# A change to a kernel

A Trainium2 kernel in Tile. Each change is traced through the code before it is run; then its result is given, and at the end why.

## The inputs

From the reference program:

~~~python
D_MODEL = 1024
BATCH = 1
SEQ = 512
DEPTH = 1
HEAD_DIM = 64
V_DIM = 2 * HEAD_DIM
N_HEADS = D_MODEL // V_DIM
D_QK = 2 * N_HEADS * HEAD_DIM
D_V = N_HEADS * V_DIM
D_CONV = D_MODEL
CONV_WIDTH = 31
D_FF = 4 * D_MODEL
N_BRANCH = 2
N_MOD = 6
ROPE_THETA = 10000.0
Q_BLOCK = 128
EPS = 1e-6
D_IN = 2 * D_CONV + 2 * D_QK + D_V + N_BRANCH * D_MODEL
kernel_name = "hybrid_conformer_diffattn_block"
_first_inputs = setup_inputs
_narrow_inputs = setup_inputs
~~~

The reference program's inputs, by name, type and shape:

~~~text
x: float32 [1, 512, 1024]
c: float32 [1, 1024]
w_ada: float32 [1, 1024, 6144]
b_ada: float32 [1, 6144]
pre_norm1: float32 [1, 1024]
post_norm1: float32 [1, 1024]
w_in: float32 [1, 1024, 7168]
conv_w: float32 [1, 31, 1024]
conv_b: float32 [1, 1024]
conv_ln_g: float32 [1, 1024]
conv_ln_b: float32 [1, 1024]
conv_w_out: float32 [1, 1024, 1024]
conv_b_out: float32 [1, 1024]
lambda_q1: float32 [1, 64]
lambda_k1: float32 [1, 64]
lambda_q2: float32 [1, 64]
lambda_k2: float32 [1, 64]
head_norm: float32 [1, 128]
w_o: float32 [1, 1024, 1024]
pre_norm2: float32 [1, 1024]
post_norm2: float32 [1, 1024]
w_ff1: float32 [1, 1024, 4096]
w_ff2: float32 [1, 4096, 1024]
~~~

## The kernel

This version passes the check below. Parts that the changes do not touch are left out, as marked.

~~~python
from contextlib import ExitStack
import numpy as np
import concourse.bass as bass
import concourse.tile as tile
from concourse import mybir
from concourse.masks import make_causal_mask, make_identity
from concourse._compat import with_exitstack
F32 = mybir.dt.float32
F32R = mybir.dt.float32r
BF16 = mybir.dt.bfloat16
AF = mybir.ActivationFunctionType
ALU = mybir.AluOpType
AX = mybir.AxisListType
P = 128
D = 1024
T = 512
KT = D // P
NTB = T // P
NH = 8
HD = 64
CW = 31
PAD = CW - 1
DFF = 4 * D
# ... lines 24 to 43 stand in the diff
        return ps.tile([P, T], F32, tag="pj", name=name, bufs=2)
    def ps_wide(name):
        return ps.tile([P, 2, T], F32, tag="s", name=name, bufs=2)
    def ps_t(name):
        return ps.tile([P, T], F32, tag="t", name=name)
    def ps_o(name):
        return ps.tile([P, T], F32, tag="o", name=name)
    p0_stack = ExitStack()
# ... lines 52 to 86 stand in the diff
        def at(ct, sl=slice(0, width)):
            i = ct // 2
            if pairs[i] is None:
                pairs[i] = planes.tile([P, 2, w], F32, tag=f"{slot}{i}", name=f"{name}{i}")
            return pairs[i][:, ct % 2, sl]
        def pair(i):
            at(2 * i)
            return pairs[i]
        at.pair = pair
# ... lines 96 to 105 stand in the diff
        n = nsplit[kind] = nsplit.get(kind, 0) + 1
        every = CFG.get("dma_" + kind, 0)
        if every == 1 or (every > 1 and n % every):
            nc.scalar.activation(r32(lo), raw, AF.Copy, scale=-1.0)
            nc.gpsimd.dma_start(r32(lo), raw, accum_op=ALU.add)
        else:
            nc.vector.tensor_tensor(r32(lo), raw, hi, ALU.subtract)
    def raw_tile(shape, name):
        return wp.tile(shape, F32, tag="raw", name=f"raw_{name}", bufs=CFG["raw"])
    def split_w(raw, shape, name, kind):
        hi = wp.tile(shape, F32, tag="hi", name=f"hi_{name}", bufs=CFG["hi"])
        lo = wp.tile(shape, F32, tag="lo", name=f"lo_{name}", bufs=CFG["lo"])
        sub_w(hi, lo, raw, kind)
        return hi, lo
    def w_cols(w, col, name, kind):
# ... lines 121 to 148 stand in the diff
    nc.scalar.activation(cs, pt[:, 0:8], AF.Silu)
    nc.vector.tensor_scalar(bada1, bada, 1.0, None, ALU.add)
    ssx = small("ssx", NTB)
# ... lines 152 to 161 stand in the diff
        raw = raw_tile([P, 2, nfirst * P], "f")
        rows = w_in[k * P:(k + 1) * P]
        nc.sync.dma_start(raw[:, 0], rows[:, 0:nfirst * P])
        nc.sync.dma_start(raw[:, 1], rows[:, D:D + nfirst * P])
        return split_w(raw, [P, 2, nfirst * P], "f", "first")
    for k0, nk in ((0, 1), (1, 1), (2, 2), (4, 2), (6, 2)):
        n = nk * P
        accs = []
        for i, base in enumerate((D, 0)):
            wa = p0.tile([P, KT, 2 * P], F32, tag="wa", name="wa", bufs=3)
            c0 = base + k0 * P
            nc.sync.dma_start(wa[:, :, 0:n], w_ada[:, c0:c0 + n].rearrange("(k p) c -> p k c", p=P))
            acc = p0.tile([P, 2 * P], F32, tag="acc", name="acc", bufs=4)
# ... lines 175 to 182 left out
        for j in range(nk):
            k = k0 + j
            po = ps_o("mod")
            for i in range(2):
                nc.tensor.matmul(po[:, i:i + 1], accs[i][1][:, j * P:(j + 1) * P], ones[:, 0:1], start=True, stop=True)
            nc.vector.scalar_tensor_tensor(s1[:, k:k + 1], po[:, 0:1], bada1[:, 8 + k:9 + k], pre1[:, k:k + 1], ALU.add, ALU.mult)
            nc.vector.tensor_scalar(sh1[:, k:k + 1], po[:, 1:2], bada[:, k:k + 1], None, ALU.add)
            pt = ps_t("xT")
            for tb in range(NTB):
                nc.tensor.transpose(pt[:, tb * P:(tb + 1) * P], x_sb[:, tb, k * P:(k + 1) * P], ident)
            h = plane("h")
            nc.scalar.activation(r32(HH(k)), pt, AF.Identity, bias=sh1[:, k:k + 1], scale=s1[:, k:k + 1])
            nc.scalar.activation(h, pt, AF.Identity, bias=sh1[:, k:k + 1], scale=s1[:, k:k + 1])
            nc.vector.tensor_tensor(r32(HL(k)), h, HH(k), ALU.subtract)
            hi, lo = firsts[j]
# ... lines 198 to 207 stand in the diff
    nc.vector.tensor_copy(cw, po[:, 0:KT * CW].rearrange("p (k c) -> p k c", c=CW))
    for i in range(KT // 2):
        nc.gpsimd.memset(U.pair(i)[:, :, 0:PAD], 0.0)
    lprod = p0.tile([P, 2, HD], F32, name="lprod")
    lsum = small("lsum", 2)
    nc.vector.tensor_tensor(lprod, lamv[:, 0:2], lamv[:, 2:4], ALU.mult)
    nc.vector.tensor_reduce(lsum, lprod, AX.X, ALU.add)
    lexp = small("lexp", 2)
    nc.scalar.activation(lexp, lsum, AF.Exp)
# ... lines 217 to 222 stand in the diff
            for j in range(CW):
                for ct in (c0, c0 + 1):
                    while not u_done[ct]:
                        yield
                    src = U(ct, slice(j, j + T))
                    wcol = cw[:, ct, j:j + 1]
                    if j == 0:
                        nc.scalar.activation(ACC(ct), src, AF.Identity, bias=conv_b[:, ct:ct + 1], scale=wcol)
# ... lines 231 to 286 stand in the diff
        A, B = slice(0, HD), slice(HD, P)
        if is_q:
            hi, lo = plane("qhi"), plane("qlo")
        else:
            hi, lo = plane("khi"), qk("lo")
        nc.scalar.copy(r32(hi), f)
        nc.vector.tensor_tensor(r32(lo), f, hi, ALU.subtract)
        t0, t1 = qk("t0"), qk("t1")
        other = lo if is_q else hi
        nc.sync.dma_start(t0[A], hi[A])
# ... lines 297 to 310 stand in the diff
            for i in range(2):
                sl = slice((b0 + i) * P, (b0 + i + 1) * P)
# ... lines 313 to 333 stand in the diff
                o = s[:, b, 0:n]
                nc.tensor.matmul(o, r32(qt[:, qs]), r32(kt[:, 0:n]), start=True, stop=False)
                nc.tensor.matmul(o, r32(qt[rows, qs]), r32(klo[rows, 0:n]), start=False, stop=False)
# ... lines 337 to 522 stand in the diff
            nc.vector.tensor_scalar(xn, X(2 * tb + i), rs, None, ALU.mult)
# ... lines 524 to 530 stand in the diff
                ct = 4 * i + q
                qs = slice(q * P, (q + 1) * P)
                nc.scalar.activation(r32(H2H(ct, tsl)), pt[:, qs], AF.Identity, bias=sh2[:, ct:ct + 1], scale=s2[:, ct:ct + 1])
                nc.vector.tensor_scalar(h[:, qs], pt[:, qs], s2[:, ct:ct + 1], sh2[:, ct:ct + 1], ALU.mult, ALU.add)
            for q in range(2):
# ... lines 536 to 553 stand in the diff
        if c < 16:
# ... lines 555 to 618 stand in the diff
def rope_tables():
    half = HD // 2
    inv = np.float32(10000.0) ** (-np.arange(0, HD, 2, dtype=np.float32) / np.float32(HD))
    ang = inv[:, None] * np.arange(T, dtype=np.float32)[None, :]
    cos, sin = np.cos(ang), np.sin(ang)
    return np.concatenate([cos] * 4), np.concatenate([-sin, sin] * 2)
def build(arrays):
    import concourse.bacc as _bacc
    nc = _bacc.Bacc("TRN2", target_bir_lowering=False, num_devices=1)
    io = {}
    for n, a in arrays.items():
        io[n.removeprefix("in_").removesuffix("_dram")] = nc.dram_tensor(
# ... lines 631 to 642 left out
~~~

## The check

Each version is built for the chip and then run in the instruction-level simulator with its race detector on. The run must end, and the outputs must be finite and agree with the reference within bounds. A version can fail by a data race, a semaphore race, a deadlock, NaN or inf, wrong values, a read of memory that it has not written, or a refusal by the build. The simulator fills memory that was never written with NaN and refuses most reads of bytes that still belong to an earlier tile. Tile gives a tile its slot at its first write; tiles of one tag take their slots in the order in which the code first writes them, while other ready work may be reordered; a deadlock over slots is found when the kernel is built.

## Change 1, to the kernel above

~~~diff
--- before.py
+++ after.py
@@ -24,20 +24,28 @@
 EPS = 1e-6
 LAM_INIT = 0.2
 NEG = -1e30
-CFG = dict(pump_u=4, pump_g=4, pump_r=3, dma_u=2, dma_g=2, dma_r=0, dma_p=1, dma_f1=0, dma_f2=0, raw=2, hi=3, lo=3, qk=13, vb=3, plane=5)
+CFG = dict(raw=3, hi=3, lo=3, ahead=1, araw=1, qk=12, vb=3, plane=5,
+           dma_u=2, dma_g=2, dma_r=0, dma_c=0, dma_o=0, dma_f1=0, dma_f2=0, dma_first=1,
+           r_u=0.7, r_g=0.7, r_p0=0.5, r_p=0.5, r_c=0.2,
+           d1=1.5, d2=1.3, d3=0.6, evac=50, tail=1, co_att=6, nsplit=2)
 def r32(ap):
     return ap.bitcast(F32R)
+def halves(n=2):
+    return [slice(i * T, (i + 1) * T) for i in range(n)]
 @with_exitstack
 def block_kernel(ctx, tc, io, out):
     nc = tc.nc
     w_in, w_ada = io["w_in"][0], io["w_ada"][0]
+    w_co, w_o, w_ff1, w_ff2 = io["conv_w_out"][0], io["w_o"][0], io["w_ff1"][0], io["w_ff2"][0]
+    x_src = io["x"][0].rearrange("(b p) d -> b p d", p=P)
+    out_v = out[0].rearrange("(b p) d -> b p d", p=P)
     const = ctx.enter_context(tc.tile_pool(name="const", bufs=1))
     planes = ctx.enter_context(tc.tile_pool(name="planes", bufs=1))
     wp = ctx.enter_context(tc.tile_pool(name="wp", bufs=1))
-    tmp = ctx.enter_context(tc.tile_pool(name="tmp", bufs=CFG["plane"]))
+    tmp = ctx.enter_context(tc.tile_pool(name="tmp", bufs=1))
     ps = ctx.enter_context(tc.tile_pool(name="ps", bufs=1, space=bass.MemoryType.PSUM))
     def plane(name):
-        return tmp.tile([P, T], F32, tag="plane", name=name)
+        return tmp.tile([P, T], F32, tag="plane", name=name, bufs=CFG["plane"])
     def small(name, n):
         return tmp.tile([P, n], F32, tag="small", name=name, bufs=16)
     def ps_proj(name):
@@ -52,35 +60,35 @@
     p0 = p0_stack.enter_context(tc.tile_pool(name="p0", bufs=1))
     pa = p0.tile([P, P], F32, name="pa")
     pb = p0.tile([P, P], F32, name="pb")
-    nc.sync.dma_start(pa[0:8], io["c"].rearrange("o (r c) -> (o r) c", c=P))
-    nc.sync.dma_start(pa[8:56], io["b_ada"].rearrange("o (r c) -> (o r) c", c=P))
-    nc.sync.dma_start(pa[56:64], io["pre_norm1"].rearrange("o (r c) -> (o r) c", c=P))
+    nc.scalar.dma_start(pa[0:8], io["c"].rearrange("o (r c) -> (o r) c", c=P))
+    nc.scalar.dma_start(pa[8:56], io["b_ada"].rearrange("o (r c) -> (o r) c", c=P))
+    nc.scalar.dma_start(pa[56:64], io["pre_norm1"].rearrange("o (r c) -> (o r) c", c=P))
+    x_sb = p0.tile([P, NTB, D], F32, name="x_sb")
+    for tb in range(NTB):
+        nc.sync.dma_start(x_sb[:, tb], x_src[tb])
     ident = const.tile([P, P], F32, name="ident")
     make_identity(nc, ident)
     ones = const.tile([P, P], F32, name="ones")
     nc.vector.memset(ones, 1.0)
-    identb = const.tile([P, P], BF16, name="identb")
-    nc.vector.tensor_copy(identb, ident)
-    maskf = p0.tile([P, P], F32, name="maskf")
-    make_causal_mask(nc, maskf, NEG)
-    maskb = const.tile([P, P], BF16, name="maskb")
-    nc.vector.tensor_copy(maskb, maskf)
+    onesd = const.tile([P, P], F32, name="onesd")
+    nc.vector.memset(onesd, 1.0 / D)
     mhalf = const.tile([P, 4], F32, name="mhalf")
     nc.vector.memset(mhalf, -0.5)
+    epsc = const.tile([P, 1], F32, name="epsc")
+    nc.vector.memset(epsc, EPS)
+    identb = const.tile([P, P], BF16, name="identb")
+    maskb = const.tile([P, P], BF16, name="maskb")
     pac = const.tile([P, 64], F32, name="pac")
-    pbc = const.tile([P, 41], F32, name="pbc")
+    pbc = const.tile([P, 57], F32, name="pbc")
     bada1 = const.tile([P, 48], F32, name="bada1")
     cw = const.tile([P, KT, CW], F32, name="cw")
-    s1 = const.tile([P, KT], F32, name="s1")
-    sh1 = const.tile([P, KT], F32, name="sh1")
-    s2 = const.tile([P, KT], F32, name="s2")
-    sh2 = const.tile([P, KT], F32, name="sh2")
     cs = const.tile([P, KT], F32, name="cs")
+    s1, sh1, s2, sh2, g1, g2 = (const.tile([P, KT], F32, name=n) for n in ("s1", "sh1", "s2", "sh2", "g1", "g2"))
     hnc = const.tile([P, 1], F32, name="hnc")
     neglam = const.tile([P, 1], F32, name="neglam")
     bada = pac[:, 8:56]
     pre1 = pac[:, 56:64]
-    conv_b, ln_g, ln_b, b_out, pre2 = (pbc[:, 8 * i:8 * i + 8] for i in range(5))
+    conv_b, ln_g, ln_b, b_out, pre2, post1, post2 = (pbc[:, 8 * i:8 * i + 8] for i in range(7))
     def group(slot, name, width=T):
         w = PAD + T if slot == "U" else T
         pairs = [None] * (KT // 2)
@@ -96,10 +104,9 @@
         return at
     U, ACC, GC, GA = group("U", "u", PAD + T), group("ACC", "acc"), group("GC", "gc"), group("GA", "ga")
     HH, HL = group("HH", "hh"), group("HL", "hl")
-    def rstd_of(dst, ss, scale, bias, n):
-        ms = small("ms", n)
-        nc.gpsimd.tensor_scalar(ms, ss, scale, bias, ALU.mult, ALU.add)
-        nc.gpsimd.tensor_tensor(dst, ms, mhalf[:, 0:n], ALU.pow)
+    def rstd_of(dst, ms):
+        nc.gpsimd.tensor_scalar(ms[:, 0:1], ms[:, 0:1], ms[:, 1:2] if ms.shape[1] == 2 else 0.0, EPS, ALU.add, ALU.add)
+        nc.gpsimd.tensor_tensor(dst, ms[:, 0:1], mhalf[:, 0:1], ALU.pow)
     nsplit = {}
     def sub_w(hi, lo, raw, kind):
         nc.scalar.copy(r32(hi), raw)
@@ -121,28 +128,66 @@
         raw = raw_tile([P, KT, P], name)
         nc.sync.dma_start(raw, w[:, col:col + P].rearrange("(k p) c -> p k c", p=P))
         return split_w(raw, [P, KT, P], name, kind)
+    def w_v(g, kk):
+        raw = raw_tile([P, 4, 2 * P], "v")
+        c0 = 4 * D + 2 * g * P
+        nc.sync.dma_start(raw, w_in[kk * T:(kk + 1) * T, c0:c0 + 2 * P].rearrange("(k p) c -> p k c", p=P))
+        return split_w(raw, [P, 4, 2 * P], "v", "r")
+    def w_rows(w, k, name, kind):
+        raw = raw_tile([P, D], name)
+        nc.sync.dma_start(raw, w[k * P:(k + 1) * P])
+        return split_w(raw, [P, D], name, kind)
+    w_specs, w_ready = [], []
+    def next_w():
+        while w_specs and len(w_ready) <= CFG["ahead"]:
+            fn, *args = w_specs.pop(0)
+            w_ready.append(fn(*args))
+        return w_ready.pop(0)
     def mm3(o, sh, sl, mh, ml, first, last):
         nc.tensor.matmul(o, r32(sh), r32(mh), start=first, stop=False)
         nc.tensor.matmul(o, r32(sh), r32(ml), start=False, stop=False)
         nc.tensor.matmul(o, r32(sl), r32(mh), start=False, stop=last)
-    def proj(w, col, mh, ml, o, name, kind):
-        hi, lo = w_cols(w, col, name, kind)
+    clk = dict(t=0.0, bg=0.0, rate=0.0, resume=0.0)
+    att_q, bg_q = [], []
+    def tick(dt):
+        clk["t"] += dt
+        clk["bg"] += dt * clk["rate"]
+        while bg_q and clk["bg"] >= 1.0:
+            clk["bg"] -= 1.0
+            if next(bg_q[0], "end") == "end":
+                bg_q.pop(0)
+        while att_q and clk["t"] >= clk["resume"]:
+            d = next(att_q[0], None)
+            if d is None:
+                att_q.pop(0)
+            else:
+                clk["resume"] = clk["t"] + d
+    def drain_att():
+        while att_q:
+            if next(att_q[0], None) is None:
+                att_q.pop(0)
+    def drain_bg(left=0):
+        while len(bg_q) > left:
+            if next(bg_q[0], "end") == "end":
+                bg_q.pop(0)
+    def proj(mh, ml, o):
+        hi, lo = next_w()
         for k in range(KT):
             mm3(o, hi[:, k], lo[:, k], mh(k), ml(k), k == 0, k == KT - 1)
-    x_sb = p0.tile([P, NTB, D], F32, name="x_sb")
-    x_src = io["x"][0].rearrange("(b p) d -> b p d", p=P)
-    for tb in range(NTB):
-        nc.sync.dma_start(x_sb[:, tb], x_src[tb])
+            tick(0.65)
+    nfirst = 3
+    for ct in range(nfirst, KT):
+        w_specs += [(w_cols, w_in, ct * P, "ua", "u"), (w_cols, w_in, D + ct * P, "ub", "u")]
+    for ct in range(KT):
+        w_specs += [(w_cols, w_in, 5 * D + ct * P, "gate", "g"), (w_cols, w_in, 6 * D + ct * P, "gate", "g")]
+    for g in range(NH // 2):
+        for c0 in (2 * D, 3 * D, 2 * D + T, 3 * D + T):
+            w_specs.append((w_cols, w_in, c0 + g * P, "qk", "r"))
+        w_specs += [(w_v, g, 0), (w_v, g, 1)]
+    for ct in range(KT):
+        w_specs.append((w_cols, w_co, ct * P, "co", "c"))
     cwr = p0.tile([CW, D], F32, name="cwr")
     lamv = p0.tile([P, 4, HD], F32, name="lamv")
-    def late_params():
-        for i, n in enumerate(("conv_b", "conv_ln_g", "conv_ln_b", "conv_b_out", "pre_norm2")):
-            nc.gpsimd.dma_start(pb[8 * i:8 * i + 8], io[n].rearrange("o (r c) -> (o r) c", c=P))
-        nc.gpsimd.dma_start(pb[40:41], io["head_norm"])
-        nc.gpsimd.dma_start(cwr, io["conv_w"][0])
-        for i, n in enumerate(("lambda_q1", "lambda_q2", "lambda_k1", "lambda_k2")):
-            nc.gpsimd.dma_start(lamv[:, i], io[n][0].partition_broadcast(P))
-    late_params()
     pt = ps_t("pa_t")
     nc.tensor.transpose(pt[:, 0:64], pa[0:64], ident[0:64, 0:64])
     nc.vector.tensor_copy(pac, pt[:, 0:64])
@@ -152,10 +197,9 @@
     rsx = small("rsx", NTB)
     for tb in range(NTB):
         junk = p0.tile([P, D], F32, tag="junk", name="junk")
-        nc.scalar.activation(junk, x_sb[:, tb], AF.Square, accum_out=ssx[:, tb:tb + 1])
-        rstd_of(rsx[:, tb:tb + 1], ssx[:, tb:tb + 1], 1.0 / D, EPS, 1)
-        nc.scalar.activation(x_sb[:, tb], x_sb[:, tb], AF.Copy, scale=rsx[:, tb:tb + 1])
-    nfirst = 3
+        nc.scalar.activation(junk, x_sb[:, tb], AF.Square, scale=D ** -0.5, accum_out=ssx[:, tb:tb + 1])
+        rstd_of(rsx[:, tb:tb + 1], ssx[:, tb:tb + 1])
+        nc.vector.tensor_scalar(x_sb[:, tb], x_sb[:, tb], rsx[:, tb:tb + 1], None, ALU.mult)
     grp_s = [ps_wide("g0"), ps_wide("g1")]
     grp = [ps_proj("g2"), ps_proj("g3"), grp_s[0][:, 0], grp_s[0][:, 1], grp_s[1][:, 0], grp_s[1][:, 1]]
     def first_chunk(k):
@@ -198,10 +242,20 @@
             for i in range(2 * nfirst):
                 sl = (slice(None), i % 2, slice((i // 2) * P, (i // 2 + 1) * P))
                 mm3(grp[i], hi[sl], lo[sl], HH(k), HL(k), k == 0, k == KT - 1)
+    for i, n in enumerate(("conv_b", "conv_ln_g", "conv_ln_b", "conv_b_out", "pre_norm2", "post_norm1", "post_norm2")):
+        nc.sync.dma_start(pb[8 * i:8 * i + 8], io[n].rearrange("o (r c) -> (o r) c", c=P))
+    nc.sync.dma_start(pb[56:57], io["head_norm"])
+    nc.sync.dma_start(cwr, io["conv_w"][0])
+    for i, n in enumerate(("lambda_q1", "lambda_q2", "lambda_k1", "lambda_k2")):
+        nc.sync.dma_start(lamv[:, i], io[n][0].partition_broadcast(P))
+    maskf = p0.tile([P, P], F32, name="maskf")
+    make_causal_mask(nc, maskf, NEG)
+    nc.vector.tensor_copy(maskb, maskf)
+    nc.vector.tensor_copy(identb, ident)
     pt = ps_t("pb_t")
-    nc.tensor.transpose(pt[:, 0:41], pb[0:41], ident[0:41, 0:41])
-    nc.vector.tensor_copy(pbc, pt[:, 0:41])
-    nc.vector.tensor_scalar(hnc, pbc[:, 40:41], (1.0 - LAM_INIT) * float(P) ** 0.5, None, ALU.mult)
+    nc.tensor.transpose(pt[:, 0:57], pb[0:57], ident[0:57, 0:57])
+    nc.vector.tensor_copy(pbc, pt[:, 0:57])
+    nc.vector.tensor_scalar(hnc, pbc[:, 56:57], (1.0 - LAM_INIT) * float(P) ** 0.5, None, ALU.mult)
     po = ps_o("cw_t")
     for ct in range(KT):
         nc.tensor.transpose(po[:, ct * CW:(ct + 1) * CW], cwr[:, ct * P:(ct + 1) * P], ident[0:CW, 0:CW])
@@ -217,6 +271,12 @@
     nc.vector.tensor_tensor(neglam, lexp[:, 1:2], lexp[:, 0:1], ALU.subtract)
     nc.vector.tensor_scalar(neglam, neglam, -LAM_INIT, None, ALU.add)
     p0_stack.close()
+    att_stack = ExitStack()
+    ap_ = att_stack.enter_context(tc.tile_pool(name="att", bufs=1))
+    cosT = ap_.tile([P, T], F32, name="cosT")
+    sinT = ap_.tile([P, T], F32, name="sinT")
+    nc.sync.dma_start(cosT, io["cos"])
+    nc.sync.dma_start(sinT, io["sin"])
     u_done = [False] * KT
     def conv_steps():
         for c0 in range(0, KT, 2):
@@ -231,56 +291,119 @@
                     else:
                         nc.vector.scalar_tensor_tensor(ACC(ct), src, wcol, ACC(ct), ALU.mult, ALU.add)
                 yield
-    def background():
-        yield from conv_steps()
-        yield from conv_stats()
-        yield from conv_act()
-        for base, dst in ((3, sh2), (4, s2)):
+    CH, CL = group("U", "ch"), group("ACC", "cl")
+    def conv_norm():
+        tot = plane("tot")
+        nc.vector.tensor_tensor(tot, ACC(0), ACC(1), ALU.add)
+        for ct in range(2, KT):
+            nc.vector.tensor_tensor(tot, tot, ACC(ct), ALU.add)
+            if ct % 2:
+                yield
+        mean = ap_.tile([P, T], F32, tag="rl", name="mean")
+        pm = ps_t("mean")
+        nc.tensor.matmul(pm, onesd, tot, start=True, stop=True)
+        nc.scalar.copy(mean, pm)
+        yield
+        sqs = plane("sqs")
+        for ct in range(KT):
+            nc.vector.tensor_tensor(ACC(ct), ACC(ct), mean, ALU.subtract)
+            if ct == 0:
+                nc.scalar.activation(sqs, ACC(ct), AF.Square)
+            else:
+                sq = plane("sq")
+                nc.scalar.activation(sq, ACC(ct), AF.Square)
+                nc.vector.tensor_tensor(sqs, sqs, sq, ALU.add)
+            yield
+        pv = ps_t("var")
+        nc.tensor.matmul(pv, onesd, sqs, start=True, stop=True)
+        rl = ap_.tile([P, T], F32, tag="rl", name="rl")
+        nc.scalar.activation(rl, pv, AF.Sqrt, bias=epsc)
+        for i in range(4):
+            nc.vector.reciprocal(rl[:, i * P:(i + 1) * P], rl[:, i * P:(i + 1) * P])
+        yield
+        for c0 in range(0, KT, 2):
+            zs = [plane("z"), plane("z")]
+            for ct, z in zip((c0, c0 + 1), zs):
+                nc.vector.tensor_tensor(z, ACC(ct), rl, ALU.mult)
+                nc.scalar.activation(z, z, AF.Silu, bias=ln_b[:, ct:ct + 1], scale=ln_g[:, ct:ct + 1])
+            for ct, z in zip((c0, c0 + 1), zs):
+                nc.scalar.copy(r32(CH(ct)), z)
+                nc.vector.tensor_tensor(r32(CL(ct)), z, CH(ct), ALU.subtract)
+            yield
+    def ada_cols(base, half, dst):
+        acc = plane("ada")
+        col = base * D + half * T
+        for q in range(0, KT, 2):
+            raw = wp.tile([P, 2, T], F32, tag="araw", name="raw_a", bufs=CFG["araw"])
+            nc.sync.dma_start(raw, w_ada[q * P:(q + 2) * P, col:col + T].rearrange("(k p) c -> p k c", p=P))
+            for i in range(2):
+                if q + i == 0:
+                    nc.vector.tensor_scalar(acc, raw[:, 0], cs[:, 0:1], None, ALU.mult)
+                else:
+                    nc.vector.scalar_tensor_tensor(acc, raw[:, i], cs[:, q + i:q + i + 1], acc, ALU.mult, ALU.add)
+            yield
+        po = ps_t("modc")
+        for i in range(4):
+            nc.tensor.transpose(po[:, i * P:(i + 1) * P], acc[:, i * P:(i + 1) * P], ident)
+        sl = slice(half * 4, half * 4 + 4)
+        b = bada[:, base * 8 + half * 4:base * 8 + half * 4 + 4]
+        nc.vector.tensor_reduce(dst[:, sl], po.rearrange("p (k c) -> p k c", c=P), AX.X, ALU.add)
+        nc.vector.tensor_tensor(dst[:, sl], dst[:, sl], b, ALU.add)
+    def modulations():
+        for base, dst in ((4, s2), (3, sh2), (2, g1)):
             for half in range(2):
                 yield from ada_cols(base, half, dst)
         nc.vector.scalar_tensor_tensor(s2, s2, 1.0, pre2, ALU.add, ALU.mult)
-    bg = background()
-    def pump(n):
-        for _ in range(n):
-            next(bg, None)
+        nc.vector.tensor_tensor(g1, g1, post1, ALU.mult)
+    def gate_mod():
+        for half in range(2):
+            yield from ada_cols(5, half, g2)
+        nc.vector.tensor_tensor(g2, g2, post2, ALU.mult)
+    def gate_rows(cols, slot):
+        rows = planes.tile([P, 2, T], F32, tag=slot, name=f"rows_{slot}")
+        for half in range(2):
+            dg = plane("diag")
+            for i in range(4):
+                ct = half * 4 + i
+                nc.vector.tensor_scalar(dg[:, i * P:(i + 1) * P], ident, cols[:, ct:ct + 1], None, ALU.mult)
+            po = ps_t("rows")
+            nc.tensor.matmul(po, ones, dg, start=True, stop=True)
+            nc.scalar.copy(rows[:, half], po)
+        return rows
+    bg_q += [conv_steps(), conv_norm(), modulations()]
     def glu(ct, pa_, pb_):
         sg = plane("sg")
-        nc.scalar.activation(sg, pb_, AF.Sigmoid)
-        nc.vector.tensor_tensor(U(ct, slice(PAD, PAD + T)), pa_, sg, ALU.mult)
+        with tc.high_priority(offset=CFG["evac"]):
+            nc.scalar.activation(sg, pb_, AF.Sigmoid)
+            nc.vector.tensor_tensor(U(ct, slice(PAD, PAD + T)), pa_, sg, ALU.mult)
         u_done[ct] = True
     for ct in range(nfirst):
         glu(ct, grp[2 * ct], grp[2 * ct + 1])
-    att_stack = ExitStack()
-    ap_ = att_stack.enter_context(tc.tile_pool(name="att", bufs=1))
-    cosT = ap_.tile([P, T], F32, name="cosT")
-    sinT = ap_.tile([P, T], F32, name="sinT")
-    nc.sync.dma_start(cosT, io["cos"])
-    nc.sync.dma_start(sinT, io["sin"])
+    clk["rate"] = CFG["r_u"]
     for ct in range(nfirst, KT):
-        oa = ps_proj("ua")
-        proj(w_in, ct * P, HH, HL, oa, "ua", "u")
-        pump(CFG["pump_u"])
-        ob = ps_proj("ub")
-        proj(w_in, D + ct * P, HH, HL, ob, "ub", "u")
-        glu(ct, oa, ob)
-        pump(CFG["pump_u"])
+        o = ps_wide("uab")
+        proj(HH, HL, o[:, 0])
+        proj(HH, HL, o[:, 1])
+        glu(ct, o[:, 0], o[:, 1])
+    clk["rate"] = CFG["r_g"]
     for ct in range(KT):
-        for dst, base in ((GC, 5 * D), (GA, 6 * D)):
+        for dst in (GC, GA):
             o = ps_proj("gate")
-            proj(w_in, base + ct * P, HH, HL, o, "gate", "g")
-            nc.scalar.activation(dst(ct), o, AF.Sigmoid)
-            pump(CFG["pump_g"])
-    def qk_tile(col, is_q, name):
+            proj(HH, HL, o)
+            with tc.high_priority(offset=CFG["evac"]):
+                nc.scalar.activation(dst(ct), o, AF.Sigmoid)
+    def qk_tile(is_q, name):
         o = ps_proj(name)
-        proj(w_in, col, HH, HL, o, name, "r")
+        proj(HH, HL, o)
         f = plane("qf")
-        nc.scalar.activation(f, o, AF.Copy, scale=HD ** -0.5 if is_q else 1.0)
+        with tc.high_priority(offset=CFG["evac"]):
+            nc.scalar.activation(f, o, AF.Copy, scale=HD ** -0.5 if is_q else 1.0)
         sw = plane("qs")
         for b in range(4):
             s = (b ^ 1) * 32
             nc.sync.dma_start(sw[b * 32:(b + 1) * 32], f[s:s + 32])
+        nc.vector.tensor_tensor(f, f, cosT, ALU.mult)
         nc.vector.tensor_tensor(sw, sw, sinT, ALU.mult)
-        nc.vector.tensor_tensor(f, f, cosT, ALU.mult)
         nc.vector.tensor_tensor(f, f, sw, ALU.add)
         def qk(n):
             return ap_.tile([P, T], F32, tag="qk", name=f"{name}_{n}", bufs=CFG["qk"])
@@ -297,14 +420,9 @@
         nc.sync.dma_start(t0[B], other[A])
         nc.sync.dma_start(t1[A], other[B])
         nc.sync.dma_start(t1[B], hi[B])
-        return (t0, t1, lo)
+        return t0, t1, lo
     def v_tiles(g):
-        hl = []
-        for kk in range(2):
-            raw = raw_tile([P, 4, 2 * P], "v")
-            c0 = 4 * D + 2 * g * P
-            nc.sync.dma_start(raw, w_in[kk * T:(kk + 1) * T, c0:c0 + 2 * P].rearrange("(k p) c -> p k c", p=P))
-            hl.append(split_w(raw, [P, 4, 2 * P], "v", "r"))
+        hl = [next_w(), next_w()]
         vts = [ap_.tile([P, NTB, 2 * P], F32, tag="v", name="vt", bufs=CFG["vb"]) for j in range(2)]
         for b0 in (0, 2):
             o = ps_proj("v")
@@ -313,21 +431,24 @@
                 for k in range(KT):
                     hi, lo = hl[k // 4]
                     mm3(o[:, i * 2 * P:(i + 1) * 2 * P], HH(k, sl), HL(k, sl), hi[:, k % 4], lo[:, k % 4], k == 0, k == KT - 1)
+                    tick(0.33)
             ov = o.rearrange("p (b j c) -> p b j c", j=2, c=P)
             for j in range(2):
                 vh, vl = vts[j][:, b0:b0 + 2, 0:P], vts[j][:, b0:b0 + 2, P:]
-                nc.scalar.copy(r32(vh), ov[:, :, j])
-                nc.vector.tensor_tensor(r32(vl), ov[:, :, j], vh, ALU.subtract)
+                with tc.high_priority(offset=CFG["evac"]):
+                    nc.scalar.copy(r32(vh), ov[:, :, j])
+                    nc.vector.tensor_tensor(r32(vl), ov[:, :, j], vh, ALU.subtract)
         return vts
-    def head(g, j, q, kk, vt):
-        h = 2 * g + j
-        rows = slice(j * HD, (j + 1) * HD)
-        vj = vt[j]
-        lsm = small("l", 2 * NTB)
-        po = ps_o("av")
-        for qb in range(NTB):
+    def heads(g, q, kk, vts):
+        units = [(j, qb) for j in range(2) for qb in range(NTB)]
+        probs, acc, tails = {}, {}, []
+        def scores(j, qb):
+            rows = slice(j * HD, (j + 1) * HD)
             n = (qb + 1) * P
             qs = slice(qb * P, n)
+            if qb == 0:
+                acc[j] = [small("l", 2 * NTB), None]
+            lsm = acc[j][0]
             s = ps_wide("s")
             for b in range(2):
                 qt, kt, klo = q[b][j], kk[b][j], kk[b][2]
@@ -337,186 +458,166 @@
                 nc.tensor.matmul(s[:, b, qs], identb, maskb, start=False, stop=True)
             nm = small("nm", 2)
             nc.vector.tensor_reduce(nm, s[:, :, 0:n], AX.X, ALU.max, negate=True)
-            p = ap_.tile([P, 2, T], F32, tag="p", name="p", bufs=2)
-            for b in range(2):
-                nc.scalar.activation(p[:, b, 0:n], s[:, b, 0:n], AF.Exp, bias=nm[:, b:b + 1],
+            p = [ap_.tile([P, T], F32, tag=f"p{b}", name=f"p{b}", bufs=2 - b) for b in range(2)]
+            for b in (1, 0):
+                nc.scalar.activation(p[b][:, 0:n], s[:, b, 0:n], AF.Exp, bias=nm[:, b:b + 1],
                                      accum_out=lsm[:, b * NTB + qb:b * NTB + qb + 1])
             f = small("f", 1)
             nc.vector.reciprocal(f, lsm[:, NTB + qb:NTB + qb + 1])
             nc.vector.scalar_tensor_tensor(f, lsm[:, qb:qb + 1], neglam, f, ALU.mult, ALU.mult)
-            nc.vector.scalar_tensor_tensor(p[:, 0, 0:n], p[:, 1, 0:n], f, p[:, 0, 0:n], ALU.mult, ALU.add)
+            nc.vector.scalar_tensor_tensor(p[0][:, 0:n], p[1][:, 0:n], f, p[0][:, 0:n], ALU.mult, ALU.add)
+            probs[j, qb] = p[0]
+        def turn(j, qb):
+            n = (qb + 1) * P
+            a = probs[j, qb]
             pt = ps_t("aT")
             for kb in range(qb + 1):
                 ks = slice(kb * P, (kb + 1) * P)
-                nc.tensor.transpose(pt[:, ks], p[:, 0, ks], ident)
+                nc.tensor.transpose(pt[:, ks], a[:, ks], ident)
             ah = ap_.tile([P, T], F32, tag="ah", name="ah", bufs=2)
-            al = ap_.tile([P, T], F32, tag="al", name="al", bufs=2)
+            al = ap_.tile([P, T], F32, tag="al", name="al")
             nc.scalar.copy(r32(ah[:, 0:n]), pt[:, 0:n])
             nc.vector.tensor_tensor(r32(al[:, 0:n]), pt[:, 0:n], ah[:, 0:n], ALU.subtract)
+            probs[j, qb] = ah, al
+        def weigh(j, qb):
+            if qb == 0:
+                acc[j][1] = ps_o("av")
+            po = acc[j][1]
+            ah, al = probs.pop((j, qb))
+            v = vts[j]
             for kb in range(qb + 1):
                 ks = slice(kb * P, (kb + 1) * P)
-                mm3(po[:, qs], ah[:, ks], al[:, ks], vj[:, kb, 0:P], vj[:, kb, P:], kb == 0, kb == qb)
-        on = ap_.tile([P, T], F32, tag="on", name="on")
-        ss = small("ss", NTB)
-        for qb in range(NTB):
-            qs = slice(qb * P, (qb + 1) * P)
-            nc.scalar.activation(on[:, qs], po[:, qs], AF.Square, accum_out=ss[:, qb:qb + 1])
-        l2 = small("l2", NTB)
-        nc.vector.tensor_tensor(l2, lsm[:, 0:NTB], lsm[:, 0:NTB], ALU.mult)
-        nc.vector.scalar_tensor_tensor(l2, l2, P * EPS, ss, ALU.mult, ALU.add)
-        rs = small("rs", NTB)
-        nc.gpsimd.tensor_tensor(rs, l2, mhalf, ALU.pow)
-        for qb in range(NTB):
-            qs = slice(qb * P, (qb + 1) * P)
-            nc.scalar.activation(on[:, qs], po[:, qs], AF.Copy, scale=rs[:, qb:qb + 1])
-        pt = ps_t("oT")
-        for qb in range(NTB):
-            qs = slice(qb * P, (qb + 1) * P)
-            nc.tensor.transpose(pt[:, qs], on[:, qs], ident)
-        nc.vector.scalar_tensor_tensor(GA(h), pt, hnc, GA(h), ALU.mult, ALU.mult)
-    def w_rows(w, k):
-        raw = raw_tile([P, D], "r")
-        nc.sync.dma_start(raw, w[k * P:(k + 1) * P])
-        return raw
-    def ada_block(col, acc):
-        for q in range(0, KT, 2):
-            raw = raw_tile([P, 2, T], "a")
-            nc.sync.dma_start(raw, w_ada[q * P:(q + 2) * P, col:col + T].rearrange("(k p) c -> p k c", p=P))
-            for i in range(2):
-                if q + i == 0:
-                    nc.vector.tensor_scalar(acc, raw[:, 0], cs[:, 0:1], None, ALU.mult)
-                else:
-                    nc.vector.scalar_tensor_tensor(acc, raw[:, i], cs[:, q + i:q + i + 1], acc, ALU.mult, ALU.add)
-            yield
-    def ada_cols(base, half, dst):
-        acc = plane("ada")
-        yield from ada_block(base * D + half * T, acc)
-        po = ps_o("modc")
-        for i in range(4):
-            nc.tensor.matmul(po[:, i:i + 1], acc[:, i * P:(i + 1) * P], ones[:, 0:1], start=True, stop=True)
-        sl = slice(half * 4, half * 4 + 4)
-        b = bada[:, base * 8 + half * 4:base * 8 + half * 4 + 4]
-        nc.vector.tensor_tensor(dst[:, sl], po[:, 0:4], b, ALU.add)
-    def ada_row(base, half, dst, brow, grow):
-        acc = plane("ada")
-        yield from ada_block(base * D + half * T, acc)
-        po = ps_o("modr")
-        nc.tensor.matmul(po, ones, acc, start=True, stop=True)
-        nc.vector.tensor_tensor(brow, po, brow, ALU.add)
-        nc.vector.tensor_tensor(dst, brow, grow, ALU.mult)
-    onesd = const.tile([P, P], F32, name="onesd")
-    nc.vector.memset(onesd, 1.0 / D)
-    epsc = const.tile([P, 1], F32, name="epsc")
-    nc.vector.memset(epsc, EPS)
-    rl = ap_.tile([P, T], F32, name="rl")
-    def conv_stats():
-        tot = plane("tot")
-        nc.vector.tensor_tensor(tot, ACC(0), ACC(1), ALU.add)
-        for ct in range(2, KT):
-            nc.vector.tensor_tensor(tot, tot, ACC(ct), ALU.add)
-            if ct % 2:
-                yield
-        pm = ps_o("mean")
-        nc.tensor.matmul(pm, onesd, tot, start=True, stop=True)
-        for ct in range(KT):
-            nc.vector.tensor_tensor(ACC(ct), ACC(ct), pm, ALU.subtract)
-        pv = ps_o("var")
-        for ct in range(KT):
-            sq = plane("sq")
-            nc.scalar.activation(sq, ACC(ct), AF.Square)
-            nc.tensor.matmul(pv, onesd, sq, start=ct == 0, stop=ct == KT - 1)
-        nc.scalar.activation(rl, pv, AF.Sqrt, bias=epsc)
-        nc.vector.reciprocal(rl, rl)
-        yield
-    def conv_act():
-        for c0 in range(0, KT, 2):
-            zs = [plane("z"), plane("z")]
-            for ct, z in zip((c0, c0 + 1), zs):
-                nc.vector.tensor_tensor(z, ACC(ct), rl, ALU.mult)
-                nc.scalar.activation(z, z, AF.Silu, bias=ln_b[:, ct:ct + 1], scale=ln_g[:, ct:ct + 1])
-            for ct, z in zip((c0, c0 + 1), zs):
-                nc.scalar.copy(r32(CH(ct)), z)
-                nc.vector.tensor_tensor(r32(CL(ct)), z, CH(ct), ALU.subtract)
-            if c0 % 4:
-                yield
-    CH, CL = group("U", "ch"), group("ACC", "cl")
-    prev = None
+                o = po[:, qb * P:(qb + 1) * P]
+                nc.tensor.matmul(o, r32(ah[:, ks]), r32(v[:, kb, 0:P]), start=kb == 0, stop=False)
+                nc.tensor.matmul(o, r32(ah[:, ks]), r32(v[:, kb, P:]), start=False, stop=False)
+            for kb in range(qb + 1):
+                ks = slice(kb * P, (kb + 1) * P)
+                nc.tensor.matmul(o, r32(al[:, ks]), r32(v[:, kb, 0:P]), start=False, stop=kb == qb)
+        def norm(j):
+            lsm, po = acc[j]
+            on = ap_.tile([P, T], F32, tag="on", name="on")
+            ss = small("ss", NTB)
+            for qb in range(NTB):
+                qs = slice(qb * P, (qb + 1) * P)
+                nc.scalar.activation(on[:, qs], po[:, qs], AF.Square, accum_out=ss[:, qb:qb + 1])
+            l2 = small("l2", NTB)
+            nc.vector.tensor_tensor(l2, lsm[:, 0:NTB], lsm[:, 0:NTB], ALU.mult)
+            nc.vector.scalar_tensor_tensor(l2, l2, P * EPS, ss, ALU.mult, ALU.add)
+            rs = small("rs", NTB)
+            nc.gpsimd.tensor_tensor(rs, l2, mhalf, ALU.pow)
+            for qb in range(NTB):
+                qs = slice(qb * P, (qb + 1) * P)
+                nc.scalar.activation(on[:, qs], po[:, qs], AF.Copy, scale=rs[:, qb:qb + 1])
+            tails.append((2 * g + j, on))
+        def turn_back():
+            h, on = tails.pop()
+            pt = ps_t("oT")
+            for qb in range(NTB):
+                qs = slice(qb * P, (qb + 1) * P)
+                nc.tensor.transpose(pt[:, qs], on[:, qs], ident)
+            nc.vector.scalar_tensor_tensor(GA(h), pt, hnc, GA(h), ALU.mult, ALU.mult)
+        scores(*units[0])
+        yield CFG["d2"]
+        for i, u in enumerate(units):
+            if i + 1 < len(units):
+                scores(*units[i + 1])
+            yield CFG["d1"]
+            turn(*u)
+            yield CFG["d2"]
+            weigh(*u)
+            if u[1] == NTB - 1:
+                norm(u[0])
+            elif tails and u[1] == CFG["tail"]:
+                turn_back()
+            yield CFG["d3"]
+        yield CFG["d1"]
+        turn_back()
     for g in range(NH // 2):
-        base = 2 * D
-        cols = [base + g * P, base + 512 + g * P, base + D + g * P, base + D + 512 + g * P]
-        if prev:
-            head(*prev[:1], 0, *prev[1:])
-        pr = CFG["pump_r"]
-        q1 = qk_tile(cols[0], True, "q1")
-        pump(pr)
-        k1 = qk_tile(cols[2], False, "k1")
-        pump(pr)
-        q2 = qk_tile(cols[1], True, "q2")
-        pump(pr)
-        if prev:
-            head(*prev[:1], 1, *prev[1:])
-        k2 = qk_tile(cols[3], False, "k2")
-        pump(pr)
-        vt = v_tiles(g)
-        pump(pr)
-        prev = (g, (q1, q2), (k1, k2), vt)
-    for j in range(2):
-        head(*prev[:1], j, *prev[1:])
-        pump(8)
-    pump(1000)
-    att_stack.close()
-    post = ctx.enter_context(tc.tile_pool(name="post", bufs=1))
-    WOH = [post.tile([P, D], F32, tag=f"a{k}", name="woh") for k in range(KT)]
-    WOL = [post.tile([P, D], F32, tag=f"b{k}", name="wol") for k in range(KT)]
+        clk["rate"] = CFG["r_p"] if g else CFG["r_p0"]
+        q1 = qk_tile(True, "q1")
+        k1 = qk_tile(False, "k1")
+        q2 = qk_tile(True, "q2")
+        k2 = qk_tile(False, "k2")
+        vts = v_tiles(g)
+        drain_att()
+        att_q.append(heads(g, (q1, q2), (k1, k2), vts))
+    drain_bg(1)
+    clk["rate"] = CFG["r_c"]
     YH, YL = group("HH", "yh"), group("HL", "yl")
-    for ct in range(KT):
-        o = ps_proj("yc")
-        proj(io["conv_w_out"][0], ct * P, CH, CL, o, "co", "p")
+    post = None
+    WOH, WOL = [], []
+    def load_wo():
+        k = len(WOH)
+        if k < KT - 1:
+            WOH.append(post.tile([P, D], F32, tag=f"a{k}", name="woh"))
+            WOL.append(post.tile([P, D], F32, tag=f"b{k}", name="wol"))
+        else:
+            WOH.append(planes.tile([P, D], F32, tag="GA2", name="woh7"))
+            WOL.append(planes.tile([P, D], F32, tag="GA3", name="wol7"))
+        raw = raw_tile([P, D], "wo")
+        nc.sync.dma_start(raw, w_o[k * P:(k + 1) * P])
+        sub_w(WOH[k], WOL[k], raw, "o")
+    def merge(ct):
         y = plane("y")
-        nc.vector.scalar_tensor_tensor(y, o, b_out[:, ct:ct + 1], GC(ct), ALU.add, ALU.mult)
-        nc.vector.tensor_tensor(y, y, GA(ct), ALU.add)
+        nc.vector.tensor_tensor(y, GC(ct), GA(ct), ALU.add)
         nc.scalar.copy(r32(YH(ct)), y)
         nc.vector.tensor_tensor(r32(YL(ct)), y, YH(ct), ALU.subtract)
-        raw = w_rows(io["w_o"][0], ct)
-        sub_w(WOH[ct], WOL[ct], raw, "p")
-    def gate_rows(base, norm, slots, res):
-        pair, br, nr = (planes.tile([P, 2, T], F32, tag=t, name=f"g{i}_{norm}") for i, t in enumerate(slots))
-        res.append(pair)
-        srcs = (io["b_ada"][0, base * D:(base + 1) * D], io[norm][0])
-        for r, src in zip((br, nr), srcs):
-            nc.sync.dma_start(r.rearrange("p h c -> p (h c)"), src.partition_broadcast(P))
-        for half in range(2):
-            yield from ada_row(base, half, pair[:, half], br[:, half], nr[:, half])
-    g1 = []
-    for _ in gate_rows(2, "post_norm1", ("GA0", "GA1", "GC1"), g1):
-        pass
-    G1 = g1[0]
+    drain_bg_at = 0
+    for ct in range(KT):
+        if ct == CFG["co_att"]:
+            drain_att()
+            drain_bg()
+            att_stack.close()
+            post = ctx.enter_context(tc.tile_pool(name="post", bufs=1))
+        o = ps_proj("yc")
+        proj(CH, CL, o)
+        with tc.high_priority(offset=CFG["evac"]):
+            nc.vector.scalar_tensor_tensor(GC(ct), o, b_out[:, ct:ct + 1], GC(ct), ALU.add, ALU.mult)
+        if post is None:
+            if ct < 6:
+                merge(ct)
+        else:
+            if ct == CFG["co_att"]:
+                for c in range(6, ct):
+                    merge(c)
+            merge(ct)
+            for _ in range(3):
+                if len(WOH) < KT - 1:
+                    load_wo()
+    while len(WOH) < KT:
+        load_wo()
     X = group("GC", "x2")
     for tb in range(NTB):
         nc.sync.dma_start(X.pair(tb).rearrange("p h c -> p (h c)"), x_src[tb])
-    def residual(tb, halves, gr):
+    G1 = gate_rows(g1, "GA0")
+    for c in range(DFF // P):
+        w_specs.append((w_cols, w_ff1, c * P, "ff1", "f1"))
+    nkf = DFF // P
+    nend = 8
+    for c in range(nkf - nend):
+        w_specs.append((w_rows, w_ff2, c, "ff2", "f2"))
+    def residual(tb, hv, gr):
         ss = small("ss2", 2)
+        ts = []
         for i in range(2):
             junk = plane("junk2")
-            nc.scalar.activation(junk, halves[i], AF.Square, accum_out=ss[:, i:i + 1])
-        s_ = small("sst", 1)
-        nc.gpsimd.tensor_tensor(s_, ss[:, 0:1], ss[:, 1:2], ALU.add)
+            nc.scalar.activation(junk, hv[i], AF.Square, scale=D ** -0.5, accum_out=ss[:, i:i + 1])
+            t = plane("t")
+            nc.vector.tensor_tensor(t, hv[i], gr[:, i], ALU.mult)
+            ts.append(t)
         rs = small("rs2", 1)
-        rstd_of(rs, s_, 1.0 / D, EPS, 1)
+        rstd_of(rs, ss)
         for i in range(2):
-            t = plane("t")
-            nc.vector.scalar_tensor_tensor(t, halves[i], rs, gr[:, i], ALU.mult, ALU.mult)
             xs = X(2 * tb + i)
-            nc.vector.tensor_tensor(xs, xs, t, ALU.add)
+            nc.vector.scalar_tensor_tensor(xs, ts[i], rs, xs, ALU.mult, ALU.add)
+    H2H, H2L = group("U", "h2h"), group("ACC", "h2l")
     def second_norm(tb):
         ss = small("ss3", 2)
         for i in range(2):
             junk = plane("junk3")
-            nc.scalar.activation(junk, X(2 * tb + i), AF.Square, accum_out=ss[:, i:i + 1])
-        s_ = small("sst", 1)
-        nc.gpsimd.tensor_tensor(s_, ss[:, 0:1], ss[:, 1:2], ALU.add)
+            nc.scalar.activation(junk, X(2 * tb + i), AF.Square, scale=D ** -0.5, accum_out=ss[:, i:i + 1])
         rs = small("rs3", 1)
-        rstd_of(rs, s_, 1.0 / D, EPS, 1)
+        rstd_of(rs, ss)
         tsl = slice(tb * P, (tb + 1) * P)
         for i in range(2):
             xn = plane("xn")
@@ -524,7 +625,6 @@
             pt = ps_t("x2T") if i == 0 else ps_o("x2T")
             h = plane("h2")
             for q in range(4):
-                ct = 4 * i + q
                 qs = slice(q * P, (q + 1) * P)
                 nc.tensor.transpose(pt[:, qs], xn[:, qs], ident)
             for q in range(4):
@@ -536,18 +636,14 @@
                 pi = 2 * i + q
                 nc.vector.tensor_tensor(r32(H2L.pair(pi)[:, :, tsl]), h[:, 2 * q * P:2 * (q + 1) * P].rearrange("p (q c) -> p q c", c=P),
                                         H2H.pair(pi)[:, :, tsl], ALU.subtract)
-    H2H, H2L = group("U", "h2h"), group("ACC", "h2l")
     for tb in range(NTB):
         tsl = slice(tb * P, (tb + 1) * P)
         o = ps_wide("y")
-        for half in range(2):
-            hs = slice(half * T, (half + 1) * T)
+        for half, hs in enumerate(halves()):
             for k in range(KT):
                 mm3(o[:, half], YH(k, tsl), YL(k, tsl), WOH[k][:, hs], WOL[k][:, hs], k == 0, k == KT - 1)
         residual(tb, (o[:, 0], o[:, 1]), G1)
         second_norm(tb)
-    g2 = []
-    bg2 = gate_rows(5, "post_norm2", ("GA2", "GA1", "GA3"), g2)
     F0, F1 = group("HH", "f0"), group("HL", "f1")
     F2 = [None] * KT
     def fplane(c):
@@ -555,64 +651,63 @@
             return F0(c) if c < 8 else F1(c - 8)
         i = (c - 16) // 2
         if F2[i] is None:
-            F2[i] = post.tile([P, 2, T], F32, tag=f"a{i}", name="f2")
+            if i < 7:
+                F2[i] = post.tile([P, 2, T], F32, tag=f"a{i}", name="f2")
+            else:
+                F2[i] = planes.tile([P, 2, T], F32, tag="GA0", name="f2")
         return F2[i][:, c % 2]
+    bg_q.append(gate_mod())
+    clk["rate"] = 0.2
     for c in range(DFF // P):
         o = ps_proj("ff1")
-        hi, lo = w_cols(io["w_ff1"][0], c * P, "ff1", "f1")
-        spans = ((0, 3 * P), (3 * P, T)) if c < 2 else ((0, T),)
+        hi, lo = next_w()
+        spans = ((0, 3 * P), (3 * P, T)) if c < CFG["nsplit"] else ((0, T),)
         for a, b in spans:
             for k in range(KT):
                 mm3(o[:, a:b], hi[:, k], lo[:, k], H2H(k, slice(a, b)), H2L(k, slice(a, b)), k == 0, k == KT - 1)
+                if c > 3:
+                    tick(0.65)
         r = plane("r")
         nc.scalar.activation(r, o, AF.Relu)
         nc.scalar.activation(fplane(c), r, AF.Square)
-        if c > 3:
-            next(bg2, None)
-    w2 = io["w_ff2"][0]
+    drain_bg()
+    G2 = gate_rows(g2, "GA1")
     sa, sb = ps_wide("f0"), ps_wide("f1")
     fo = [(sa[:, 0], sa[:, 1]), (sb[:, 0], sb[:, 1]), (ps_t("f4"), ps_o("f5")), (ps_proj("f6"), ps_proj("f7"))]
-    nkf = DFF // P
-    nend = 8
     def f_split(c, fh, fl):
         nc.scalar.copy(r32(fh), fplane(c))
         nc.vector.tensor_tensor(r32(fl), fplane(c), fh, ALU.subtract)
-    def ff2_mm(c, tb, fh, fl, wh, wl):
-        tsl = slice(tb * P, (tb + 1) * P)
-        first, last = c == 0, c == nkf - 1
-        for half in range(2):
-            hs = slice(half * T, (half + 1) * T)
-            mm3(fo[tb][half], fh[:, tsl], fl[:, tsl], wh[:, hs], wl[:, hs], first, last)
     for c in range(nkf - nend):
-        raw = w_rows(w2, c)
-        hi, lo = split_w(raw, [P, D], "ff2", "f2")
+        hi, lo = next_w()
         fh, fl = plane("fh"), plane("fl")
         f_split(c, fh, fl)
         for tb in range(NTB):
-            ff2_mm(c, tb, fh, fl, hi, lo)
+            tsl = slice(tb * P, (tb + 1) * P)
+            for half, hs in enumerate(halves()):
+                mm3(fo[tb][half], fh[:, tsl], fl[:, tsl], hi[:, hs], lo[:, hs], c == 0, False)
     LA, LB = group("ACC", "la"), group("U", "lb")
     FH, FL = group("HH", "fh"), group("HL", "fl")
-    W2H = [post.tile([P, D], F32, tag=f"b{i}", name="w2h") for i in range(nend)]
+    W2H = [post.tile([P, D], F32, tag=f"b{i}", name="w2h") for i in range(nend - 1)]
+    W2H.append(planes.tile([P, D], F32, tag="GA3", name="w2h7"))
     def lo_plane(i, half):
         q = 2 * (i % 4) + half
         return LA(q) if i < 4 else LB(q)
     for i in range(nend):
         c = nkf - nend + i
-        raw = w_rows(w2, c)
+        raw = raw_tile([P, D], "w2")
+        nc.sync.dma_start(raw, w_ff2[c * P:(c + 1) * P])
         nc.scalar.copy(r32(W2H[i]), raw)
-        for half in range(2):
-            hs = slice(half * T, (half + 1) * T)
+        for half, hs in enumerate(halves()):
             nc.vector.tensor_tensor(r32(lo_plane(i, half)), raw[:, hs], W2H[i][:, hs], ALU.subtract)
         f_split(c, FH(i), FL(i))
-    out_v = out[0].rearrange("(b p) d -> b p d", p=P)
     for tb in range(NTB):
         tsl = slice(tb * P, (tb + 1) * P)
-        for half in range(2):
-            hs = slice(half * T, (half + 1) * T)
+        for half, hs in enumerate(halves()):
             for i in range(nend):
                 mm3(fo[tb][half], FH(i, tsl), FL(i, tsl), W2H[i][:, hs], lo_plane(i, half), False, i == nend - 1)
-        residual(tb, fo[tb], g2[0])
-        nc.sync.dma_start(out_v[tb], X.pair(tb).rearrange("p h c -> p (h c)"))
+        residual(tb, fo[tb], G2)
+        for half, hs in enumerate(halves()):
+            nc.sync.dma_start(out_v[tb][:, hs], X(2 * tb + half))
 _INS = ["x", "c", "w_ada", "b_ada", "pre_norm1", "post_norm1", "w_in", "conv_w", "conv_b", "conv_ln_g",
         "conv_ln_b", "conv_w_out", "conv_b_out", "lambda_q1", "lambda_k1", "lambda_q2", "lambda_k2",
         "head_norm", "w_o", "pre_norm2", "post_norm2", "w_ff1", "w_ff2"]
~~~

### Trace

1. The hunks, in order.
- CFG: raw 3, qk 12, araw 1, ahead 1, co_att 6; `plane` keeps bufs 5.
- Parameter loads move; `pbc` grows to 57 columns; `g1`, `g2` become columns.
- `rstd_of(dst, ms)` works in place.
- `next_w` prefetches weights; `tick` advances `bg_q` and `att_q` from inside `proj`.
- `conv_norm`, `ada_cols`, `gate_rows` use PSUM tag "t", tag "rl" (1 slot), tag "araw".
- `glu` reads `ps_wide`.
- `heads` becomes a generator: p0 2 slots, p1, al, on 1 slot each.
- Output projection: `merge`, late `post` pool, tags GA2, GA3.
- FFN: `gate_mod`, f2 on GA0, G2 on GA1.

2. Small operands. `pb[0:57]` is written as 7×8 rows plus `pb[56:57]` before its transpose; `post1` is columns 40:48, `post2` 48:56, `hnc` column 56. `scale=D ** -0.5` inside Square gives sum(x²)/D; the two halves are added through `ms[:, 1:2]`. With one column the first scalar is 0.0. `ssx`, `ss` are SBUF, legal for GpSimd. `maskb` and `identb` are written before the first scores.

3. SBUF per partition. const about 3.3 KiB; planes 4×4336 B + 5×4×4096 B = 99,264 B; wp 10×4 KiB = 40 KiB; tmp 10 KiB + small. Base about 151 KiB. att: cos/sin 4, qk 24, v 12, p 6, ah 4, al 2, on 2, rl 2 = 56 KiB. post: 14×4 = 56 KiB. The earlier version had wp 32 and post 64, so also base + 56 in effect: in bytes 3,400 + 99,264 + 40,960 + 10,752 + 57,344 = 211,720 against about 208 KiB. It fits by roughly 1 KiB. The p0 phase: wa 24, acc 4, x_sb 16, junk 4, cwr 4, the rest about 3 = 55 KiB, no larger. PSUM stays 2+4+1+1 = 8 banks.

4. Background pace. Each `proj` is 8 ticks of 0.65 = 5.2. At rate 0.7 that is 3.64 steps. U phase: 10 projs, 36.4 steps. `u_done[3]` is set after step 7, while pair (2,3) starts at step 32, so no idle spin. Gates: 16 projs, 58.2 steps, total 94.6. Each group g: 4×5.2 + 32×0.33 = 31.36, at 0.5 that is 15.7 steps. End of g0: 110.3; g1: 126.0; g2: 141.7; g3: 157.4. `conv_steps` takes 124 yields plus the ending call, 125. So `conv_norm` starts at the end of g1. Its yields: 3 + 1 + 8 + 1 + 4 = 17, plus end, steps 126 to 143. It runs through g2, interleaved with `heads(1)`.

5. Can the 5 "plane" slots lock? Step 126 writes `tot` at the boundary between g1 and g2; it is read by the mean matmul at step 129. In g2 a step falls every 2.0 clock units: step 127 at about t=2, 129 at t≈6, inside the k1 proj (5.2 to 10.4). So after the q1 proj (t=5.2) `tot` is live and q1 takes `f`, `sw`, `qhi`, `qlo`: 5 planes with `tot`. It fits. For q, `lo` is returned but only `q[b][j]` with j in 0,1 is used, so it is released after the DMAs. `sqs` lives from step 130 (t≈8) to 138 (t≈24): k1 takes 3, q2 takes 4, plus `sqs` is 5. Each `sq` is short-lived. The planes that must be held together never exceed the 5 slots, so each new write finds a slot freed. `ada` acc (steps 144 onward, g3) is likewise one long plane: 5 at most.

6. Tag "rl", one slot: `mean` is last read at ct=7; `rl` is first written after `pv`, which depends on those subtractions. No cycle. Tag "t": `pm`, `pv`, `modc`, `aT`, `oT` are each written and read inside one generator step, so each is released before the next.

7. Tag "qk", 12 slots. Per group: q 2, k 3, q 2, k 3 = 10. `heads(g)` is issued during g+1. q1 of g+1 takes slots 11 and 12 (t=5.2). k1's `lo` at t=10.4 is tile 13 and needs the slot of a j=0 tile of g, such as q1.t0, read by scores (0,0) to (0,3). Schedule of `heads`: start at 0.65; delays round up to ticks: scores(0,1) at 1.95, turn 3.9, weigh 5.2, scores(0,2) 5.85, turn 7.8, weigh 9.1, scores(0,3) 9.75. So the j=0 tiles are freed by work issued before 10.4: q1.t0, k1.t0, q2.t0, k2.t0, four slots. k1 takes three. q2 at t=15.6 needs two; one is free.

8. The second slot of step 7. The remaining tiles of g (t1 and klo) are read until scores(1,3). Continuing at about 3.9 per unit: scores(1,0) 13.65, (1,1) 17.55, (1,2) about 21.4, (1,3) about 25. So q2.t1 of g+1 waits for a slot freed by instructions issued later. Its writes are `nc.sync.dma_start(t1[A], other[B])`, reading planes `qhi`, `qlo`, which stay held. Do those later scores depend on the waiting tile? They need "s", "t", "o", "small", p0, p1, ah, al, on: none is a plane or "qk". Other ready work may be reordered, so attention can run on and free the slots. The k2 chain at t=20.8 needs 3 more and merely waits too.

9. Does attention depend on background work that needs planes? Yes through tag "t": tiles of one tag are first written in code order. In g2, `pv` ("var") is written at step 138, t≈24, and `turn(1,1)` near 23.4, `turn(1,2)` near 27. scores(1,3) at about 25 needs a p0 slot: p0 has 2, and p0 of (1,1) is freed by `turn(1,1)`, issued at the first tick past 21.45+1.5, about 23.1. Step 138 falls at total 126.0 − start offset: g2 starts at 94.64+31.36 = 126.0, so step 138 at t≈24.0. `turn(1,1)` precedes `pv`, so scores(1,3) does not wait on it. In g3 the start is 141.68; `modc` comes at step 148 (t≈12.6) and 153 (t≈22.6), before `turn(1,1)` at about 23.1. That `modc` needs the second `ada` plane, first written at step 149 (t≈14.6), before q2's planes at 15.6, so it has its slot. Its steps before `modc` need only "araw", its `nc.sync` load and VectorE. The chain stays open, narrowly. g1 has only convolution steps.

10. Tag "v", 3 slots: the second new tile waits for vts[0] of g, freed by weigh(0,3), issued long before t=20.8. hi/lo with 3 slots: the first v `next_w` holds v0 and v1, the second adds one prefetch; 3 live.

11. Order of GA writes against `merge`. `heads(3)` runs during the yc projs; heads 6 and 7 finish in `drain_att` at ct=6, before `merge(6)`. Heads 0 to 5 are drained earlier. `YH` takes HH slots after the last v matmul. `drain_bg(1)` completes CH, CL before `proj(CH, CL, o)`. `CL` on ACC slots is written after both z of the pair have read ACC. `drain_bg()` completes s2, sh2, g1.

12. `load_wo`: 3 at ct=6, 3 at ct=7, then k=6 and k=7 on GA2, GA3 after all merges. `G1` on GA0 is dead before f2[7]; `G2` on GA1; `w2h7` follows `wol7`. In `weigh`, `start=kb == 0` clears the bank's bits for finished blocks only, and data stays, as the Trainium skill's "PSUM — Partial Sum Buffer" states. `ada_cols`: transpose then free-axis sum equals the partition sum; `dst` indices match. In `glu` Scalar reads one bank, Vector the other afterwards.

13. No certain fault appears. The riskiest point is the "qk" slot for q2.t1, closed because `turn(1,1)` and scores(1,3) need no plane directly and the background work written before them on tag "t" has its planes (step 9); next is the thin SBUF margin. A pass is expected, with deadlock the main alternative.

Verdict before the run: it passes the check (chance of passing: 62 in 100).

### Result

The version passed the check.

## Why change 1 passed

A near version read memory that it had not written, or went out of bounds:

~~~text
RuntimeError: Attempt to read data for sbuf tensor ch0_4027 (id: 579) accessed memory that's potentially conflicting with
  - u0_612 (line 98, id: 102)
~~~

From that version to this one (the hunks that bear on the fault; 11 others are left out):

~~~diff
--- before.py
+++ after.py
@@ -25,8 +25,8 @@
 LAM_INIT = 0.2
 NEG = -1e30
-CFG = dict(raw=3, hi=3, lo=3, ahead=2, araw=1, qk=12, vb=3, plane=5,
-           dma_u=2, dma_g=2, dma_r=0, dma_c=0, dma_o=0, dma_f1=0, dma_f2=0, dma_first=0,
-           r_u=0.7, r_g=0.7, r_p0=0.5, r_p=0.3, r_c=0.3,
-           d1=2.5, d2=1.3, d3=0.6, evac=0, co_att=5, nsplit=3)
+CFG = dict(raw=3, hi=3, lo=3, ahead=1, araw=1, qk=12, vb=3, plane=5,
+           dma_u=2, dma_g=2, dma_r=0, dma_c=0, dma_o=0, dma_f1=0, dma_f2=0, dma_first=1,
+           r_u=0.7, r_g=0.7, r_p0=0.5, r_p=0.5, r_c=0.2,
+           d1=1.5, d2=1.3, d3=0.6, evac=50, tail=1, co_att=6, nsplit=2)
 def r32(ap):
     return ap.bitcast(F32R)
@@ -168,6 +167,6 @@
             if next(att_q[0], None) is None:
                 att_q.pop(0)
-    def drain_bg():
-        while bg_q:
+    def drain_bg(left=0):
+        while len(bg_q) > left:
             if next(bg_q[0], "end") == "end":
                 bg_q.pop(0)
@@ -538,4 +542,5 @@
         drain_att()
         att_q.append(heads(g, (q1, q2), (k1, k2), vts))
+    drain_bg(1)
     clk["rate"] = CFG["r_c"]
     YH, YL = group("HH", "yh"), group("HL", "yl")
~~~

The exposed read is `proj(CH, CL, o)`. `CH` shares the "U" slots (`group("U", "ch")`) and is written only inside `conv_norm`, which advances on background steps. By the code, `proj` traces `mh(0)` before its first `tick`, so `conv_norm` must already have written `CH(0)`. By the simulator's rule, most reads of bytes still belonging to an earlier tile are refused, this one among them.

`conv_steps` takes 125 calls. In `conv_norm`, `rl` is step 138, `CH(0)` is step 139, the last pair is step 142 and the generator ends at 143.

In the near version, `r_p=0.3` gives 94.64 + 15.68 + 3×9.408 = 138.54 steps before the "yc" loop, and nothing drains the queue. The first matmul read `CH(0)` one step before its write, while the slot still held the first `U` pair. The message names this pair: `ch0_4027` against `u0_612`.

Here `r_p=0.5` gives 157.36 steps, so `conv_norm` has ended early in g3. `drain_bg(1)` then finds only `modulations()` and does nothing. It guarantees the order at any rate; with `r_p=0.3` it would finish `conv_norm` (not run). The pass is a simulator result only.

On a chip. No chip run of this version is shown, and a pass in the simulator leaves that open.

The trace in hindsight. Step 4's count (143 of 157.4) decided it; step 13 named "qk" and the SBUF margin as the risks and left this read out.

False:
- Step 3, const "3,400": 3,968 B, total 212,288, margin about 500 B before padding.
- Step 9, "153 (t≈22.6)": step 152, t≈20.6. "step 149": 148. "`turn(1,1)` near 23.4": 23.1.
- Step 11, "`drain_bg(1)` completes CH, CL": step 142 does; the call finds one generator. "heads 6 and 7 finish in `drain_att`": head 6 ends at unit (1,1), before that call. "`drain_bg()` completes s2, sh2, g1": `sh2` is finished at step 160, before that call (163.6 steps at ct=6); the call completes only `s2` and `g1`.
- Step 12, "k=6 and k=7 on GA2, GA3": only k=7; k=6 uses `a6`, `b6`.

Step 3's `acc` and `wa` figures come from printed shapes; the left-out p0 lines were not counted. The result settles the SBUF fit and the "qk" and "t" slot doubts.

To carry over. When a producer runs as a generator paced by rate constants, count its steps up to the consumer's first traced read, or find a drain that finishes it first. This matters most when its tile reuses another tile's tag.
